# A change to a kernel

A Trainium2 kernel in raw Bass. Each change is traced through the code before it is run; then its result is given, and at the end why.

## The inputs

From the reference program:

~~~python
D_MODEL = 2048
BATCH = 1
SEQ = 256
DEPTH = 1
HEAD_DIM = 128
N_HEADS_A = 4
N_HEADS_B = 4
N_HEADS_D = 4
DIFF_DIM = HEAD_DIM // 2
CONV_CH = 512
CONV_K = 3
IDX_HEADS = 4
IDX_DIM = 64
TOPK_MAX = 256
MIX_W = 512
N_BRANCH = 4
D_FF = 4 * D_MODEL
N_BUCKETS = 32
MAX_DIST = 128
Q_BLOCK = 128
EPS = 1e-6
NEG = -1e30
IDX_SCALE = (IDX_DIM ** -0.5) * (IDX_HEADS ** -0.5)
IN_SIZES = (
    N_HEADS_A * HEAD_DIM, N_HEADS_A * HEAD_DIM, N_HEADS_A * HEAD_DIM,
    IDX_HEADS * IDX_DIM, IDX_DIM, IDX_HEADS,
    N_HEADS_B * HEAD_DIM, N_HEADS_B * HEAD_DIM, N_HEADS_B * HEAD_DIM,
    CONV_CH, CONV_CH, CONV_CH,
    N_HEADS_D * HEAD_DIM, N_HEADS_D * HEAD_DIM, N_HEADS_D * HEAD_DIM,
    N_HEADS_D,
)
D_IN = sum(IN_SIZES)
kernel_name = "hybrid_gated_dsa_diff_conv_fox"
_drawn_inputs = setup_inputs
def setup_inputs(seed: int = 0) -> dict:
    key = jax.random.key(seed)
    ks = jax.random.split(key, 24)
    n = lambda k, shape, s: jax.random.normal(k, shape, jnp.float32) * s
    D = D_MODEL
    return {
        "x": n(ks[0], (BATCH, SEQ, D), 1.0),
        "c": n(ks[1], (BATCH, D), 1.0),
        "w_ada": n(ks[2], (DEPTH, D, 6 * D), 0.5 * D ** -0.5),
        "b_ada": n(ks[3], (DEPTH, 6 * D), 0.02),
        "g_norm1": 1.0 + n(ks[4], (DEPTH, D), 0.05),
        "w_in": n(ks[5], (DEPTH, D, D_IN), D ** -0.5),
        "b_f": 2.0 + n(ks[6], (DEPTH, N_HEADS_D), 0.1),
        "conv_w": n(ks[7], (DEPTH, CONV_K, CONV_CH), CONV_K ** -0.5),
        "lam": n(ks[8], (DEPTH, 4, DIFF_DIM), 0.1),
        "g_subln": 1.0 + n(ks[9], (DEPTH, HEAD_DIM), 0.05),
        "rel_bias": n(ks[10], (N_BUCKETS, N_HEADS_A + N_HEADS_B), 0.5),
        "w_gate": n(ks[11], (DEPTH, D, N_BRANCH * D), D ** -0.5),
        "b_gate": n(ks[12], (DEPTH, N_BRANCH * D), 0.02),
        "w_branch": n(ks[13], (DEPTH, N_BRANCH, MIX_W, D), MIX_W ** -0.5),
        "w_o": n(ks[14], (DEPTH, D, D), D ** -0.5),
        "g_norm2": 1.0 + n(ks[15], (DEPTH, D), 0.05),
        "w_ff1": n(ks[16], (DEPTH, D, D_FF), D ** -0.5),
        "w_ff2": n(ks[17], (DEPTH, D_FF, D), D_FF ** -0.5),
        "g_final": 1.0 + n(ks[18], (D,), 0.05),
    }
def setup_inputs(seed=0):
    import zlib
    import numpy as np
    out = dict(_drawn_inputs(seed))
    spreads = {}
    factors = {'b_f': 64.0, 'lam': 4.81, 'g_subln': 7.835, 'b_gate': 8.0, 'g_norm2': 3.254}
    for name, (base, spread) in spreads.items():
        noise = np.random.default_rng([zlib.crc32(name.encode()), seed]).standard_normal(out[name].shape)
        drawn = base * np.exp(spread * noise) if base else spread * noise
        out[name] = __import__('jax').numpy.asarray(drawn.astype(out[name].dtype))
    for name, factor in factors.items():
        out[name] = (out[name] * factor).astype(out[name].dtype)
    return out
~~~

## The kernel

This version passes the check below. Parts that the changes do not touch are left out, as marked.

~~~python
import math
from contextlib import ExitStack
import concourse.bass as bass
from concourse import mybir
F32 = mybir.dt.float32
F32R = mybir.dt.float32r
ALU = mybir.AluOpType
ACT = mybir.ActivationFunctionType
AX_X = mybir.AxisListType.X
P = 128
D = 2048
SEQ = 256
NT = SEQ // P
KT = D // P
NB = 512
DB = D // NB
# ... lines 17 to 28 left out
LOG_COLS = P + SEQ
# ... lines 30 to 48 left out
MOD_BLOCKS = 4 * D // MOD_W
MOD_STEPS = MOD_BLOCKS * KT
ROUNDS = ["h0", "h1", "h2", "h3", "mod0", "idx_T", "idx_dots", "A_qk", "A_dots", "B_qk", "A_pT", "A_y",
          "B_dots0", "B_dots1", "mod1", "B_pT", "C_T", "B_o", "D_sums", "D_qk", "D_dots", "mod2",
# ... lines 53 to 55 left out
HI_ROUNDS = [r for r in ROUNDS if r[0] in "hmn" and len(r) == 2 or r in ("A_y", "B_y", "D_y")]
MISC, QA, KA, VA, QB, KB, VB, BG, CG, XIN = range(10)
QD, KD, VD = QA, KA, VA
# ... lines 59 to 63 left out
        self.eng, self.sem, self.base, self.n = eng, sem, 0, 0
# ... lines 65 to 83 left out
def build(nc, stream, mod_stream, bias_rows, x_in, c_cols, conv_cols, lam, g_subln, tab, b_f, mod_bias, g_norm1, g_norm2, g_final, out):
    base = (nc.sbuf_base + 31) // 32 * 32
    K = 1024
# ... lines 87 to 93 left out
    sq_junk = at("sq_junk", 48 * K, [P, D])
    Z = 80 * K
# ... lines 96 to 127 left out
    x1 = at("x1", Z + 15 * K, [P, NT, D])
    sh1 = at("sh1", Z + 31 * K, [P, D])
    gs1 = at("gs1", Z + 39 * K, [P, D])
# ... lines 131 to 139 left out
    merged = at("merged", Z + 43 * K, [P, NT, D])
    y_hi = at("y_hi", Z + 59 * K, [P, 4, NH, SEQ], F32R)
    y_lo = at("y_lo", Z + 75 * K, [P, 4, NH, SEQ], F32R)
    Bm = at("Bm", Z + 91 * K, [P, 2 * NH, SEQ])
    qkT = at("qkT", Z + 99 * K, [P, 2, NH, SEQ])
    pr = at("pr", Z + 107 * K, [P, NH, LOG_COLS])
    pr2 = at("pr2", Z + 113 * K, [P, NH, LOG_COLS])
# ... lines 147 to 157 left out
    x3 = at("x3", Z + 15 * K, [P, NT, D])
    gt1b = at("gt1b", Z + 31 * K, [P, D])
    a_hi = at("a_hi", Z + 59 * K, [P, KT, SEQ], F32R)
    a_lo = at("a_lo", Z + 75 * K, [P, KT, SEQ], F32R)
    gs2 = at("gs2", Z + 91 * K, [P, D])
    sh2b = at("sh2b", Z + 107 * K, [P, D])
    gt2b = at("gt2b", Z + 31 * K, [P, D])
    gnb = at("gnb", Z + 115 * K, [P, D])
    h2 = at("h2", Z + 43 * K, [P, NT, D])
    dist_d = nc.dram_tensor("dist_d", (8, LOG_COLS), F32, kind="Internal")
    mods_d = nc.dram_tensor("mods_d", (MOD_BLOCKS, 2, NB), F32, kind="Internal")
    x_v = x_in.rearrange("(t p) d -> p t d", p=P)
    out_v = out.rearrange("(t p) d -> p t d", p=P)
    SMALL_LOADS = 6
    OUT_PARTS = [(t, slice(k * D // 2, (k + 1) * D // 2)) for t in range(NT) for k in range(2)]
    def bcast_rows(ap, n=P):
        return ap.partition_broadcast(n)
    with ExitStack() as ctx:
        def sem(name):
            return ctx.enter_context(nc.semaphore(name))
        ps = ctx.enter_context(nc.psum_tensor("ps", [P, 2, NT, NB], F32))
        aux = ctx.enter_context(nc.psum_tensor("aux", [P, 4, NB], F32))
        loaded = [sem(f"loaded{i}") for i in range(RING)]
        hi_ready = sem("hi_ready")
        lo_ready = sem("lo_ready")
        used = sem("used")
        evacuated = sem("evacuated")
        aux_full = sem("aux_full")
        aux_free = sem("aux_free")
        aux_hi = sem("aux_hi")
        brow_in = [sem("brow_in0"), sem("brow_in1")]
        brow_used = sem("brow_used")
        consts = sem("consts")
        small_in = sem("small_in")
        x_loaded = sem("x_loaded")
        c_ready = sem("c_ready")
        cb_ready = sem("cb_ready")
        sumsq = sem("sumsq")
        root = sem("root")
        var_ready = sem("var_ready")
        h_ready = sem("h_ready")
        mod_in = [sem(f"mod_in{i}") for i in range(4)]
        mod_in2 = [sem(f"mod_late_in{i}") for i in range(2)]
        mod_used = sem("mod_used")
        acc_ready = sem("acc_ready")
        row_out = sem("row_out")
        c_in = sem("c_in")
        dist_ready = sem("dist_ready")
        dist_out = sem("dist_out")
        steps_in = sem("steps_in")
        bias_full = sem("bias_full")
        bias_turned = sem("bias_turned")
        bm_ready = sem("bm_ready")
        lam_sum = sem("lam_sum")
        lam_exp = sem("lam_exp")
        score_ready = sem("score_ready")
        score_masked = sem("score_masked")
        neg_max = sem("neg_max")
        exps = sem("exps")
        p_ready = sem("p_ready")
        u_ready = sem("u_ready")
        yc_raw = sem("yc_raw")
# ... lines 220 to 246 left out
        def _(sp):
            def load(g, slot, first=False):
                if not first:
# ... lines 250 to 286 left out
        def _(pe):
            def products(dst, acts, kt, t, slot, j, first, last, one_tile=False):
                a_h, a_l = (a[:, kt:kt + 1].to_broadcast([P, P]) if one_tile else a[:, kt, t * P:(t + 1) * P] for a in acts)
                wh, wl = (w[:, slot, j * NB:(j + 1) * NB] for w in (w_hi, w_lo))
                pe.matmul(dst, a_h, wh, start=first, stop=False)
# ... lines 292 to 330 left out
            def mod_sum(d, halves=False):
                open_aux(f"mod{d}", halves)
                pe.wait_ge(mod_used, 1 + KT * (d + 1))
                ones = triones[:, SEQ - 1:SEQ].to_broadcast([P, P])
                for k in range(2):
                    mm = pe.matmul(aux[:, 2 + k, :], ones, acc[:, k * NB:(k + 1) * NB], start=True, stop=True)
                mm.then_inc(aux_full, 1)
            def heads_T(name, first, second):
                open_aux(name)
                v = aux[:, :, :].rearrange("p (q b) (h s) -> p q (b h) s", q=2, s=SEQ)
                for q, slot in enumerate((first, second)):
                    for h in range(NH):
                        for t in range(NT):
                            mm = T(v[:, q, h, t * P:(t + 1) * P], proj[:, slot, t, h * HD:(h + 1) * HD])
                mm.then_inc(aux_full, 1)
            def scores(name, rows_of, keys_of):
                open_aux(name)
                for h in range(NH):
                    q, k = rows_of(h), keys_of(h)
                    pe.matmul(aux[:, h, 0:P], q[:, 0:P], k[:, 0:P], start=True, stop=True)
                    mm = pe.matmul(aux[:, h, P:LOG_COLS], q[:, P:SEQ], k, start=True, stop=True)
                mm.then_inc(aux_full, 1)
            def probs_T(name):
                open_aux(name)
                for h in range(NH):
                    for b in range(3):
                        mm = T(aux[:, h, b * P:(b + 1) * P], pr[:, h, b * P:(b + 1) * P])
                mm.then_inc(aux_full, 1)
            def values_T(name, slot, halves=False):
                open_aux(name, halves)
                v = aux[:, 0:2, :].rearrange("p b (h s) -> p (b h) s", s=SEQ)
                for h in range(NH):
                    pe.matmul(v[:, h, :], proj[:, slot, 0, h * HD:(h + 1) * HD], pT[:, h, 0:SEQ],
                              start=True, stop=False)
                    mm = pe.matmul(v[:, h, P:SEQ], proj[:, slot, 1, h * HD:(h + 1) * HD], pT[:, h, SEQ:LOG_COLS],
                                   start=False, stop=True)
# ... lines 367 to 378 stand in the diff
            mm.then_inc(bias_full, 1)
            pe.wait_ge(bias_turned, 1)
            block_T(x1, "h", 0, (h_ready, 1))
            unit(6, 0, cb, 6 * UC, **ada)
            block_T(x1, "h", 1, (h_ready, 2))
            unit(7, 1, cb, 7 * UC, **ada)
            block_T(x1, "h", 2, (h_ready, 3))
            def late_blocks(src, rnd, ready):
                return {0: (lambda: taken(rnd + "0"),),
                        2: (lambda: block_T(src, rnd, 2, ready(2)), lambda: taken(rnd + "1")),
                        4: (lambda: block_T(src, rnd, 3, ready(3)), lambda: taken(rnd + "2")),
                        6: (lambda: taken(rnd + "3"),)}
            unit(V_WIN, 0, hT, G_WIN, before={
                0: (lambda: taken("h0"),), 2: (lambda: taken("h1"),),
                4: (lambda: block_T(x1, "h", 3, (h_ready, 4)), lambda: taken("h2")), 6: (lambda: taken("h3"),)})
            with pe.Fori(0, 2) as i:
                pair_of_units(V_WIN + 1 + 2 * i, 1, hT, G_WIN + UC + 2 * UC * i)
            def idx_T():
                open_aux("idx_T")
                vi = aux[0:IDX_DIM, :, :].rearrange("p b (k s) -> p (b k) s", s=SEQ)
                for h in range(NH + 1):
                    for t in range(NT):
                        mm = T(vi[:, h, t * P:(t + 1) * P], proj[:, MISC, t, h * IDX_DIM:(h + 1) * IDX_DIM])
                mm.then_inc(aux_full, 1)
# ... lines 403 to 406 left out
            def diff_dots(half):
                lo = half * DD
                scores(f"B_dots{half}", lambda h: qkT[lo:lo + DD, 0, h, :], lambda h: qkT[lo:lo + DD, 1, h, :])
            def weights_T(name, n):
                pe.wait_ge(p_ready, n)
                probs_T(name)
            def conv_T():
                pe.wait_ge(u_ready, 1)
                heads_T("C_T", CG, BG)
            def diff_values():
                open_aux("B_o")
                vo = aux[:, 0:2, :].rearrange("p t (h d) -> p t h d", h=NH)
                for h in range(NH):
                    v0, v1 = (proj[:, VB, t, h * HD:(h + 1) * HD] for t in range(NT))
                    pe.matmul(vo[:, 0, h, :], pT[:, h, 0:P], v0, start=True, stop=True)
                    pe.matmul(vo[:, 1, h, :], pT[:, h, P:SEQ], v0, start=True, stop=False)
                    mm = pe.matmul(vo[:, 1, h, :], pT[:, h, SEQ:LOG_COLS], v1, start=False, stop=True)
                mm.then_inc(aux_full, 1)
            def forget_T():
                pe.wait_ge(evacuated, V_WIN + 12)
                heads_T("D_qk", QD, KD)
            def forget_sums():
                pe.wait_ge(ls_ready, 1)
                open_aux("D_sums")
                vf = aux[:, 0:2, :].rearrange("p b (h s) -> p (b h) s", s=SEQ)
                for h in range(NH):
                    pe.matmul(vf[:, h, :], lsig[:, 0, h:h + 1].to_broadcast([P, P]), triones[:, :],
                              start=True, stop=False)
                    pe.matmul(vf[:, h, P:SEQ], lsig[:, 1, h:h + 1].to_broadcast([P, P]), triones[:, 0:P],
                              start=False, stop=True)
                pe.matmul(aux[:, 2, 0:NH], triones[:, 0:P], lsig[:, 0, :], start=True, stop=True)
                pe.matmul(aux[:, 2, NH:2 * NH], triones[:, P:SEQ], lsig[:, 0, :], start=True, stop=False)
                pe.matmul(aux[:, 2, NH:2 * NH], triones[:, 0:P], lsig[:, 1, :], start=False, stop=True)\
                    .then_inc(aux_full, 1)
# ... lines 441 to 450 stand in the diff
            for u in range(5, WIN_UNITS):
                unit(V_WIN + u, u % 2, hT, G_WIN + u * UC, before=mixer_steps.get(u, {}))
            mod_sum(2)
            def gate_stage(m):
                yT = (y_hi[:, MIXERS[m]], y_lo[:, MIXERS[m]])
                g0, v0 = G_GATE + m * DB * (UC + BC), V_GATE + m * 2 * DB
                with pe.Fori(0, DB // 2) as i:
                    for b in range(2):
                        g = g0 + (2 * i + b) * (UC + BC)
                        v = v0 + 2 * (2 * i + b)
                        unit(v, 1, hT, g, slot0=b * (UC + BC))
                        if b == 0:
                            if m == 0:
                                pe.wait_ge(yc_ready, 1)
                            else:
                                taken({1: "A_y", 2: "B_y", 3: "D_y"}[m])
                        unit(v + 1, 0, yT, g + UC, slot0=b * (UC + BC) + UC, n=BC)
            gate_stage(0)
            mod_sum(3)
            weights_T("D_pT", 3)
            gate_stage(1)
            mod_sum(4)
            pe.wait_ge(yb_ready, 1)
            open_aux("B_y", halves=True)
# ... lines 475 to 480 left out
            mod_sum(5)
            values_T("D_y", VD, halves=True)
            gate_stage(3)
            mod_sum(6)
# ... lines 485 to 490 left out
            mod_sum(7)
# ... lines 492 to 503 left out
            def group(q, first=False):
                v, g = V_FF + 2 * DB * q, G_FF + 2 * DB * UC * q
                for j in range(DB):
                    before = {3: (lambda: hidden_T(q, j - 1),)} if j else late_h2 if first else {}
                    unit(v + j, (1 + j) % 2, hT, g + j * UC, before=before)
                v, g = v + DB, g + DB * UC
                stands = lambda n: pe.wait_ge(aux_free, len(ROUNDS) + 4 * q + n)
                for j in range(DB):
                    before = {} if j else {0: (lambda: stands(3),), 3: (lambda: hidden_T(q, DB - 1),),
                                           6: (lambda: stands(4),)}
                    unit(v + j, (1 + j) % 2, aT, g + j * UC, before=before)
            group(0, True)
            with pe.Fori(1, FF_GROUPS) as q:
                group(q)
        @block.scalar
        def _(act):
            link = Links(act, act_step)
            def split(g, slot):
                act.wait_ge(loaded[slot], (g - slot) * 4 + 16)
                if not (isinstance(g, int) and g < RING):
                    act.wait_ge(used, g - RING + 1)
                act.activation(w_hi[:, slot, :], raw[:, slot, :], ACT.Copy).then_inc(hi_ready, 1)
            def ahead(g, slot0=0, n=UC, before={}, last=False):
                for c in range(n):
                    for step in before.get(c, ()):
                        step()
                    if not (last and c >= n - RING):
                        split(g + RING + c, (slot0 + c) % RING)
            act.dma_start(cc[:, 0, :], c_cols).then_inc(c_in, 16)
            act.wait_ge(c_in, 16)
# ... lines 534 to 551 stand in the diff
            auxw = aux[:, :, :].rearrange("p b n -> p (b n)")
            aux8 = aux[:, :, :].rearrange("p b (k s) -> p (b k) s", s=SEQ)
            aux4 = aux[:, 0:2, :].rearrange("p b (h s) -> p (b h) s", s=SEQ)
            def hi_from_aux(dst, src, name):
                act.wait_ge(aux_full, RND[name] + 1)
                act.activation(dst, src, ACT.Copy).then_inc(aux_hi, 1)
            def block_hi(rnd, n):
                hi_from_aux(act_hi[:, 4 * n:4 * n + 4, :], aux8[:, 4 * (n % 2):4 * (n % 2) + 4, :], f"{rnd}{n}")
            def take_aux(dst, src, name, func=ACT.Copy):
                act.wait_ge(aux_full, RND[name] + 1)
                act.activation(dst, src, func).then_inc(aux_free, 1)
            def take_qk(name):
                take_aux(qkT[:, :, :, :].rearrange("p q h s -> p (q h s)"), auxw, name)
            def take_pT(name):
                take_aux(pT[:, :, :], aux[:, :, 0:LOG_COLS], name)
            def take_mod(d):
                if d:
                    act.wait_ge(row_out, 16 * d)
                act.wait_ge(aux_full, RND[f"mod{d}"] + 1)
                act.activation(mod_lines[32:33, :], aux[32:33, 2, :], ACT.Copy)
                act.activation(mod_lines[64:65, :], aux[64:65, 3, :], ACT.Copy).then_inc(aux_free, 1)
                act.wait_ge(aux_free, RND[f"mod{d}"] + 1)
                act.dma_start(mods_d.ap()[d], mod_lines[32:65:32, :]).then_inc(row_out, 16)
            def exps_of(buf, c, n, heads):
                act.wait_ge(neg_max, n)
                for h in heads:
                    for t, (c0, c1) in enumerate(((0, P), (P, LOG_COLS))):
                        act.activation(buf[:, h, c0:c1], buf[:, h, c0:c1], ACT.Exp, bias=nmax[:, c, t, h:h + 1],
                                       accum_out=esum[:, c, t, h:h + 1]).then_inc(exps, 1)
# ... lines 581 to 583 left out
            ahead(6 * UC)
            block_hi("h", 1)
            ahead(7 * UC)
            block_hi("h", 2)
            def log_f():
                act.wait_ge(f_abs, 1)
                link(act.activation(lsig2[:, :, :], lsig2[:, :, :], ACT.Exp, scale=-1.0))
                act.activation(lsig2[:, :, :], lsig2[:, :, :], ACT.Ln, bias=1.0).then_inc(f_log, 1)
            def conv_hi():
                act.wait_ge(yc_raw, 1)
                act.activation(y_hi[:, 2, :, :], pr[:, :, 0:SEQ], ACT.Copy).then_inc(yc_hi, 1)
            def norm_root():
                act.wait_ge(yb_var, 1)
                act.activation(rec[:, 1, :, :], rec[:, 0, :, :], ACT.Sqrt).then_inc(yb_root, 1)
            G = G_WIN
            ahead(G, before={4: (lambda: block_hi("h", 3),)})
            with act.Fori(0, 2) as i:
                for b in range(2):
                    ahead(G + UC + (2 * i + b) * UC)
            first, second = (0, 1), (2, 3)
            mixer_steps = {
                5: {0: (lambda: take_mod(0),), 1: (lambda: take_aux(iqT[:, :, :], aux8[0:IDX_DIM, 0:NH + 1, :], "idx_T"),),
                    3: (lambda: take_aux(pr[:, :, :], aux[:, :, 0:LOG_COLS], "idx_dots", ACT.Relu),),
                    5: (lambda: take_qk("A_qk"),)},
# ... lines 608 to 623 stand in the diff
                act.wait_ge(used, G + (u + 1) * UC)
                act.wait_ge(evacuated, V_WIN + u)
                act.activation(proj[:, (0, QA, KA, VA, QB, KB, VB, BG, CG, XIN, QD, KD, VD)[u]], ps[:, u % 2],
                               ACT.Copy).then_inc(evacuated, 1)
            def gate_stage(m):
                g0 = G_GATE + m * DB * (UC + BC)
                with act.Fori(0, DB // 2) as i:
                    for b in range(2):
                        g, s = g0 + (2 * i + b) * (UC + BC), b * (UC + BC)
                        ahead(g, s)
                        act.wait_ge(evacuated, V_GATE + 2 * (m * DB + 2 * i + b) + 1)
# ... lines 635 to 640 stand in the diff
            gate_stage(1)
            take_mod(4)
            hi_from_aux(y_hi[:, 1, :, :], aux4, "B_y")
            gate_stage(2)
            take_mod(5)
            hi_from_aux(y_hi[:, 3, :, :], aux4, "D_y")
            gate_stage(3)
            take_mod(6)
            for n in range(2):
                block_hi("m", n)
            def squares(n, added):
                act.wait_ge(x_added, added)
                for t in range(NT):
                    sq = act.activation(h2[:, t, n * NB:(n + 1) * NB], x3[:, t, n * NB:(n + 1) * NB], ACT.Square,
                                        accum_out=ss4[:, t, n:n + 1])
                sq.then_inc(squared, 1)
            def squares_last(n, added):
                act.activation(spare[:, :], rstd[:, 0:1], ACT.Sqrt)
                squares(n, added)
            def late_hi(rnd):
                return {2: (lambda: block_hi(rnd, 2),), 4: (lambda: block_hi(rnd, 3),)}
            for n in range(DB):
                ahead(G_WO + n * UC, before={} if n else late_hi("m"))
                (squares if n < DB - 1 else squares_last)(n, n + 1)
            norm_root_of(2)
            take_mod(7)
# ... lines 667 to 671 left out
            def hidden_hi(q, j):
                act.wait_ge(aux_full, len(ROUNDS) + 4 * q + j + 1)
                act.activation(a_hi[:, 4 * j:4 * j + 4, :], aux4, ACT.Copy).then_inc(aux_hi, 1)
# ... lines 675 to 692 left out
        def _(dve):
# ... lines 694 to 716 left out
            def next_block(d):
                dve.wait_ge(acc_ready, d)
            def lo_from_aux(dst, src, hi, name):
                dve.wait_ge(aux_hi, HI_ROUNDS.index(name) + 1)
                dve.tensor_tensor(dst, src, hi.bitcast(F32), ALU.subtract).then_inc(aux_free, 1)
            aux8 = aux[:, :, :].rearrange("p b (k s) -> p (b k) s", s=SEQ)
            aux4 = aux[:, 0:2, :].rearrange("p b (h s) -> p (b h) s", s=SEQ)
            def block_lo(rnd, n):
                lo_from_aux(act_lo[:, 4 * n:4 * n + 4, :], aux8[:, 4 * (n % 2):4 * (n % 2) + 4, :],
# ... lines 726 to 748 left out
                link(dve.tensor_scalar(nlam[:, :], nlam[:, :], -LAM_INIT, None, ALU.add))
            def mean_squares():
                dve.tensor_scalar(ss[:, :], ss[:, :], 1.0 / D, EPS, ALU.mult, ALU.add).then_inc(var_ready, 1)
            def inverse_root(n):
                dve.wait_ge(root, n)
                link(dve.reciprocal(rstd[:, :], rstd[:, :]))
            def first_means():
                dve.wait_ge(sumsq, NT)
                mean_squares()
            def evac_begin(v_end):
                dve.wait_ge(used, v_end)
            def norm_mult(dst, src, n, scale):
                col = slice(n * NB, (n + 1) * NB)
                for t in range(NT):
                    link.step(dve.scalar_tensor_tensor(dst[:, t, col], src[:, t, col], rstd[:, t:t + 1],
                                                       scale[:, col], ALU.mult, ALU.mult))
            def norm_shift(dst, n, shift):
                col = slice(n * NB, (n + 1) * NB)
                link.wait()
                dve.tensor_tensor(dst[:, :, col], dst[:, :, col], wide(shift[:, col], NT), ALU.add)\
                    .then_inc(h_ready, 1)
            def ada_evac(u, dst, i):
                b = u % 2 if isinstance(u, int) else None
                dve.wait_ge(brow_in[b], 16 * i + 16)
                dve.tensor_tensor(dst, ps[:, b, 0, :], brow[:, b, :], ALU.add).then_inc(evacuated, 1)
# ... lines 774 to 780 stand in the diff
                evac_begin((u + 1) * UC)
                ada_evac(u, sh1[:, u * NB:(u + 1) * NB], u // 2)
            def scale_block(n):
                dve.wait_ge(evacuated, DB + n + 1)
                col = slice(n * NB, (n + 1) * NB)
                link(dve.scalar_tensor_tensor(gs1[:, col], zt[:, 0, 0, :], 1.0, gs1[:, col], ALU.add, ALU.mult))
            def h_block(n):
# ... lines 788 to 794 stand in the diff
                evac_begin((u + 1) * UC)
                ada_evac(u, zt[:, 0, 0, :], u // 2)
            def softmax_max(buf, c):
                link.step(dve.tensor_reduce(nmax[:, c, 0, :], buf[:, :, 0:P], AX_X, ALU.max, negate=True))
                dve.tensor_reduce(nmax[:, c, 1, :], buf[:, :, P:LOG_COLS], AX_X, ALU.max, negate=True)\
                    .then_inc(neg_max, 1)
            def weigh(buf, r, last=None):
                for t, (c0, c1) in enumerate(((0, P), (P, LOG_COLS))):
                    f = r[:, t, :].unsqueeze(2).to_broadcast([P, NH, c1 - c0])
                    ins = dve.tensor_tensor(buf[:, :, c0:c1], buf[:, :, c0:c1], f, ALU.mult)
                    if t == 0 or last is None:
                        link.step(ins)
                if last is not None:
                    ins.then_inc(last, 1)
            def logits(buf, scale, head0, name):
                dve.wait_ge(aux_full, RND[name] + 1)
                link.step(dve.scalar_tensor_tensor(buf[:, :, 0:P], aux[:, :, 0:P], scale,
                                                   Bm[:, head0:head0 + NH, P:SEQ], ALU.mult, ALU.add))
                dve.scalar_tensor_tensor(buf[:, :, P:LOG_COLS], aux[:, :, P:LOG_COLS], scale,
                                         Bm[:, head0:head0 + NH, :], ALU.mult, ALU.add).then_inc(aux_free, 1)
                link.wait()
                dve.wait_ge(aux_free, RND[name] + 1)
            ahead(G_WIN, before={**h_block(DB - 1), 4: (lambda: block_lo("h", 3),)})
            evac_begin(G_WIN + UC)
# ... lines 819 to 833 left out
            def index_scores():
                dve.wait_ge(aux_free, RND["idx_dots"] + 1)
                for t, (c0, c1) in enumerate(spans):
                    link.step(dve.tensor_scalar(score[:, c0:c1], pr[:, 0, c0:c1], iws[:, t, 0:1], 0.0,
                                                ALU.mult, ALU.add))
                link.wait()
                for h in range(1, NH):
                    for t, (c0, c1) in enumerate(spans):
                        ins = dve.scalar_tensor_tensor(score[:, c0:c1], pr[:, h, c0:c1], iws[:, t, h:h + 1],
# ... lines 843 to 860 left out
            def sparse_logits():
                dve.wait_ge(bm_ready, 1)
                logits(pr, HD ** -0.5, 0, "A_dots")
                for t, (c0, c1) in enumerate(spans):
                    link.step(dve.tensor_tensor(pr[:, :, c0:c1], pr[:, :, c0:c1],
                                                selm[:, c0:c1].unsqueeze(1).to_broadcast([P, NH, c1 - c0]), ALU.add))
                link.wait()
                softmax_max(pr, 0)
            def softmax_end(n):
                dve.wait_ge(exps, n * NT * NH)
                link(dve.reciprocal(rec[:, 0, :, :], esum[:, 0, :, :]))
                weigh(pr, rec[:, 0], p_ready)
            def log_forget():
# ... lines 874 to 876 left out
            def diff_logits(c, buf):
                logits(buf, DD ** -0.5, NH, f"B_dots{c}")
                softmax_max(buf, c)
            def diff_weights0():
                dve.wait_ge(exps, 2 * NT * NH)
                link(dve.reciprocal(rec[:, 0, :, :], esum[:, 0, :, :]))
                weigh(pr, rec[:, 0])
            def diff_weights1():
# ... lines 885 to 887 left out
                weigh(pr2, rec[:, 1])
                link.wait()
                dve.tensor_tensor(pr[:, :, :], pr[:, :, :], pr2[:, :, :], ALU.add).then_inc(p_ready, 1)
            def diff_norm():
                dve.wait_ge(aux_free, RND["B_o"] + 1)
# ... lines 893 to 907 left out
            def conv_tap(d):
                if d == 0:
                    dve.wait_ge(aux_free, RND["C_T"] + 1)
                for k in range(NH):
                    if d == 0:
                        ins = dve.tensor_scalar(pr[:, k, 0:SEQ], qkT[:, 0, k, :], convw[:, k, 2:3], None, ALU.mult)
                    else:
                        ins = dve.scalar_tensor_tensor(pr[:, k, d:SEQ], qkT[:, 0, k, 0:SEQ - d],
                                                       convw[:, k, 2 - d:3 - d], pr[:, k, d:SEQ], ALU.mult, ALU.add)
                    link.step(ins)
                link.wait()
            def conv_end():
                dve.tensor_tensor(pr[:, :, 0:SEQ], pr[:, :, 0:SEQ], qkT[:, 1, :, :], ALU.mult).then_inc(yc_raw, 1)
            def conv_lo():
                dve.wait_ge(yc_hi, 1)
                dve.tensor_tensor(y_lo[:, 2, :, :], pr[:, :, 0:SEQ], y_hi[:, 2, :, :].bitcast(F32), ALU.subtract)\
                    .then_inc(yc_ready, 1)
            def forget_terms():
                dve.wait_ge(aux_full, RND["D_sums"] + 1)
                link(dve.tensor_scalar(Ftok[:, :, :].rearrange("p t h -> p (t h)"), aux[:, 2, 0:2 * NH], 1.0, None,
                                       ALU.mult))
                for h in range(NH):
                    for t, (c0, c1) in enumerate(spans):
                        ins = dve.tensor_scalar(pr[:, h, c0:c1], aux4[:, h, 0:c1 - c0], -1.0, Ftok[:, t, h:h + 1],
                                                ALU.mult, ALU.add)
                        if (h, t) == (NH - 1, 1):
                            ins.then_inc(aux_free, 1)
                        else:
                            link.step(ins)
            def forget_logits():
                link.wait()
                dve.wait_ge(aux_free, RND["D_sums"] + 1)
                dve.wait_ge(dm_ready, 1)
                dve.wait_ge(aux_full, RND["D_dots"] + 1)
                link.step(dve.scalar_tensor_tensor(pr[:, :, 0:P], aux[:, :, 0:P], HD ** -0.5, pr[:, :, 0:P],
                                                   ALU.mult, ALU.add))
                dve.scalar_tensor_tensor(pr[:, :, P:LOG_COLS], aux[:, :, P:LOG_COLS], HD ** -0.5,
                                         pr[:, :, P:LOG_COLS], ALU.mult, ALU.add).then_inc(aux_free, 1)
                link.wait()
                dve.wait_ge(aux_free, RND["D_dots"] + 1)
                softmax_max(pr, 0)
            mixer_steps = {
                5: {0: (lambda: next_block(1),), 1: (small_inputs,), 4: (index_scores,), 6: (lambda: top8(0),),
# ... lines 951 to 967 stand in the diff
                with dve.Fori(0, DB // 2) as i:
                    for b in range(2):
                        n = 2 * i + b
                        g, s = g0 + n * (UC + BC), b * (UC + BC)
                        ahead(g, s, after=mod_steps(3 * KT + 4 * (m * DB + n), 8 * i + 4 * b, m > 1))
                        evac_begin(g + UC)
                        dve.wait_ge(brow_in[b], (ADA_UNITS + m * DB) * 8 + 16 * i + 16)
                        dve.tensor_tensor(zt[:, 0], ps[:, 1], wide(brow[:, b, :], NT), ALU.add).then_inc(evacuated, 1)
                        ahead(g + UC, s + UC, BC)
                        evac_begin(g + UC + BC)
                        dve.wait_ge(gate_ready, m * DB + n + 1)
                        col = bass.ts(n, NB)
                        if m == 0:
                            dve.tensor_tensor(merged[:, :, col], ps[:, 0], zt[:, 0], ALU.mult).then_inc(evacuated, 1)
                        else:
                            dve.tensor_tensor(zt[:, 0], ps[:, 0], zt[:, 0], ALU.mult).then_inc(evacuated, 1)
                            dve.wait_ge(evacuated, V_GATE + 2 * (m * DB + n) + 2)
                            if m > 1:
                                dve.wait_ge(merged_ready, (m - 2) * DB + n + 1)
                            dve.tensor_tensor(merged[:, :, col], merged[:, :, col], zt[:, 0], ALU.add)\
                                .then_inc(merged_ready, 1)
            gate_stage(0)
            next_block(4)
            gate_stage(1)
            next_block(5)
            lo_from_aux(y_lo[:, 1, :, :], aux4, y_hi[:, 1, :, :], "B_y")
            gate_stage(2)
            next_block(6)
            lo_from_aux(y_lo[:, 3, :, :], aux4, y_hi[:, 3, :, :], "D_y")
            gate_stage(3)
            next_block(7)
# ... lines 999 to 1012 left out
            for n in range(DB):
                g = G_WO + n * UC
                def residual(n=n):
                    evac_begin(G_WO + (n + 1) * UC)
                    dve.wait_ge(*((x_added, n) if n else (x_in_again, 32)))
                    add_to_x(V_WO + n, slice(n * NB, (n + 1) * NB), (n + 1) % 2, 0, gt1b)
# ... lines 1019 to 1025 left out
            inverse_root(2)
# ... lines 1027 to 1033 left out
            def hidden_lo(q, j):
                dve.wait_ge(aux_hi, len(HI_ROUNDS) + 4 * q + j + 1)
                dve.tensor_tensor(a_lo[:, 4 * j:4 * j + 4, :], aux4, a_hi[:, 4 * j:4 * j + 4, :].bitcast(F32),
                                  ALU.subtract).then_inc(aux_free, 1)
            def ff_group(q, start=False, last=False):
# ... lines 1039 to 1045 left out
                for j in range(DB):
# ... lines 1047 to 1051 left out
                    add_to_x(v + j, slice(j * NB, (j + 1) * NB), (1 + j) % 2, j % 2, gt2b,
# ... lines 1053 to 1059 left out
            inverse_root(3)
# ... lines 1061 to 1065 left out
        def _(pool):
            link = Links(pool, pool_step)
            for dst, src in ((mod_lines[0:2 * MOD_BLOCKS, :], mod_bias), (convw[:, :, :], conv_cols), (tabT[:, :], tab),
                             (bf[:, :], bcast_rows(b_f[0:1, :])), (gsub[:, :], bcast_rows(g_subln[0:1, :])),
                             (lamb[:, :, :].rearrange("p a d -> p (a d)"), bcast_rows(lam[0:1, :]))):
                pool.dma_start(dst, src).then_inc(small_in, 16)
            link(pool.memset(ident[:, :], 0.0))
            pool.affine_select(out=ident[:, :], in_=ident[:, :], compare_op=ALU.not_equal, fill=1.0, base=0,
                               pattern=[[-1, P]], channel_multiplier=1).then_inc(consts, 1)
            link(pool.memset(mirror[:, :], 0.0))
            pool.affine_select(out=mirror[:, :], in_=mirror[:, :], compare_op=ALU.not_equal, fill=1.0, base=1 - P,
                               pattern=[[1, P]], channel_multiplier=1).then_inc(consts, 1)
            link(pool.memset(triones[:, :], 1.0))
            pool.affine_select(out=triones[:, :], in_=triones[:, :], compare_op=ALU.is_ge, fill=0.0, base=0,
                               pattern=[[1, SEQ]], channel_multiplier=-1).then_inc(consts, 1)
            def bias_of(r):
                return bcast_rows(bias_rows[bass.ds(r, 1), :])
            for b in range(2):
                pool.dma_start(brow[:, b, :], bcast_rows(bias_rows[b:b + 1, :])).then_inc(brow_in[b], 16)
# ... lines 1085 to 1113 left out
            pool.wait_ge(consts, 1)
# ... lines 1115 to 1130 left out
            def mod_of(r):
                return bcast_rows(mods_d.ap()[2 * r:2 * r + 2].rearrange("d h n -> (d h n)").unsqueeze(0))
# ... lines 1133 to 1137 left out
            causal(pr[:, :, 0:P], pr[:, :, P:LOG_COLS], [[0, NH]], dm_ready)
# ... lines 1139 to 1147 left out
            pool.dma_start(x3[:, :, :], x_v).then_inc(x_in_again, 16)
# ... lines 1149 to 1153 left out
            pool.dma_start(gnb[:, :], bcast_rows(g_norm2[0:1, :])).then_inc(scale_in, 16)
# ... lines 1155 to 1158 left out
            pool.dma_start(gnb[:, :], bcast_rows(g_final[0:1, :])).then_inc(gfin_in, 16)
# ... lines 1160 to 1165 left out
def kernel(**inputs):
# ... lines 1167 to 1174 left out
    pad = np.zeros((D, NB - IK0 - IDX_DIM - 2 * NH), w_in.dtype)
    w_ada, b_ada = i["w_ada"][0], i["b_ada"][0]
    stream = [tiles(w_ada[:, :2 * D])]
    stream += [tiles(np.concatenate([iq, ik, iw, fd, pad], axis=1))]
    stream += [tiles(w) for w in (qa, ka, va, qb, kb, vb, bg, cg, xin, qd, kd, vd)]
    for m in MIXERS:
        gate = tiles(i["w_gate"][0][:, m * D:(m + 1) * D]).reshape(DB, UC, P, CK * NB)
# ... lines 1182 to 1184 left out
    for q in range(FF_GROUPS):
        stream += [tiles(i["w_ff1"][0][:, q * D:(q + 1) * D]), tiles(i["w_ff2"][0][q * D:(q + 1) * D, :])]
    stream = np.concatenate(stream, axis=0)
    b_gate = i["b_gate"][0].reshape(4, DB, NB)
    arrays = {
        "stream": stream,
        "mod_stream": np.ascontiguousarray(w_ada[:, 2 * D:].reshape(KT, P, MOD_BLOCKS, MOD_W).transpose(2, 0, 1, 3))
        .reshape(MOD_STEPS, P, MOD_W),
        "bias_rows": np.concatenate([b_ada[:2 * D].reshape(-1, NB)] + [b_gate[m] for m in MIXERS], axis=0),
# ... lines 1194 to 1200 left out
        "mod_bias": b_ada[2 * D:].reshape(2 * MOD_BLOCKS, NB),
        "g_norm1": i["g_norm1"].reshape(1, D),
        "g_norm2": i["g_norm2"].reshape(1, D),
        "g_final": i["g_final"].reshape(1, D),
# ... lines 1205 to 1208 left out
    args.append(nc.dram_tensor("out_x", (SEQ, D), F32, kind="ExternalOutput").ap())
    build(nc, *args)
    r = run_bass_kernel_spmd(nc, [{f"in_{k}": a for k, a in arrays.items()}], core_ids=[0])
    return r.results[0]["out_x"].reshape(1, SEQ, D)
~~~

## The check

Each version is built for the chip and then run in the instruction-level simulator with its race detector on. The run must end, and the outputs must be finite and agree with the reference within bounds. A version can fail by a data race, a semaphore race, a deadlock, NaN or inf, wrong values, a read of memory that it has not written, or a refusal by the build. The simulator fills memory that was never written with NaN and refuses most reads of bytes that still belong to an earlier tile.

## Change 1, to the kernel above

~~~diff
--- before.py
+++ after.py
@@ -367,12 +367,12 @@
                 mm.then_inc(aux_full, 1)
             cb = (csil_hi, csil_lo)
             hT = (act_hi, act_lo)
-            pe.wait_ge(consts, 3)
             pe.wait_ge(cb_ready, 1)
             ada = dict(tiles=1, one_tile=True)
             pair_of_units(0, 0, cb, 0, **ada)
             with pe.Fori(1, 3) as i:
                 pair_of_units(2 * i, 0, cb, 2 * UC * i, **ada)
+            pe.wait_ge(consts, 3)
             pe.wait_ge(steps_in, 16)
             for b in range(4):
                 mm = pe.matmul(aux[:, b, :], mirror[:, :], steps[:, 2 * b:2 * b + 2, :], start=True, stop=True)
@@ -441,10 +441,10 @@
             mixer_steps = {
                 5: {0: (lambda: mod_sum(0),), 1: (idx_T,), 3: (idx_dots,), 5: (lambda: heads_T("A_qk", QA, KA),)},
                 7: {0: (lambda: qk_dots("A_dots"),), 2: (lambda: heads_T("B_qk", QB, KB),)},
-                8: {0: (lambda: weights_T("A_pT", 1),), 2: (lambda: values_T("A_y", VA),),
-                    4: (lambda: diff_dots(0),), 6: (lambda: diff_dots(1),)},
-                9: {0: (lambda: mod_sum(1),), 6: (lambda: weights_T("B_pT", 2),)},
-                10: {1: (conv_T,), 4: (diff_values,)},
+                8: {1: (lambda: weights_T("A_pT", 1),), 3: (lambda: values_T("A_y", VA),),
+                    5: (lambda: diff_dots(0),), 7: (lambda: diff_dots(1),)},
+                9: {0: (lambda: mod_sum(1),), 7: (lambda: weights_T("B_pT", 2),)},
+                10: {2: (conv_T,), 4: (diff_values,)},
                 11: {4: (forget_sums,)},
                 12: {1: (forget_T,), 3: (lambda: qk_dots("D_dots"),)},
             }
@@ -534,18 +534,25 @@
             act.activation(cc[:, 1, :], cc[:, 0, :], ACT.Sigmoid).then_inc(c_ready, 1)
             for s in range(RING):
                 split(s, s)
-            act.dma_start(x1[:, :, :], x_v).then_inc(x_loaded, 16)
-            act.dma_start(gs1[:, :], bcast_rows(g_norm1[0:1, :])).then_inc(x_loaded, 16)
+            def load_x(t, k):
+                half = slice(k * D // 2, (k + 1) * D // 2)
+                act.dma_start(x1[:, t, half], x_v[:, t, half]).then_inc(x_loaded, 16)
+            def load_g(k):
+                half = slice(k * D // 2, (k + 1) * D // 2)
+                act.dma_start(gs1[:, half], bcast_rows(g_norm1[0:1, half])).then_inc(x_loaded, 16)
             def lambda_exp():
                 act.wait_ge(lam_sum, 1)
                 act.activation(lsum[:, 2:4], lsum[:, 0:2], ACT.Exp).then_inc(lam_exp, 1)
             def x_squares(t):
-                act.wait_ge(*((sumsq, t) if t else (x_loaded, 32)))
+                act.wait_ge(*((sumsq, t) if t else (x_loaded, 16 * 4)))
                 act.activation(sq_junk[:, :], x1[:, t, :], ACT.Square, accum_out=ss[:, t:t + 1]).then_inc(sumsq, 1)
             def norm_root_of(n):
                 act.wait_ge(var_ready, n)
                 act.activation(rstd[:, :], ss[:, :], ACT.Sqrt).then_inc(root, 1)
-            norm_steps = {1: {4: (lambda_exp,)}, 2: {0: (lambda: x_squares(0),), 4: (lambda: x_squares(1),)},
+            norm_steps = {0: {0: (lambda: load_x(0, 0),), 4: (lambda: load_x(0, 1),)},
+                          1: {0: (lambda: load_x(1, 0),), 4: (lambda: load_x(1, 1), lambda_exp)},
+                          2: {0: (lambda: load_g(0),), 3: (lambda: load_g(1),), 4: (lambda: x_squares(0),),
+                              7: (lambda: x_squares(1),)},
                           3: {3: (lambda: norm_root_of(1),)}}
             for u in range(6):
                 ahead(u * UC, before=norm_steps.get(u, {}))
@@ -608,16 +615,15 @@
                 6: {0: (log_f,)},
                 7: {2: (lambda: take_qk("B_qk"),), 3: (lambda: exps_of(pr, 0, 1, first),),
                     5: (lambda: exps_of(pr, 0, 1, second),)},
-                8: {0: (lambda: take_pT("A_pT"),), 2: (lambda: hi_from_aux(y_hi[:, 0, :, :], aux4, "A_y"),),
-                    5: (lambda: exps_of(pr, 0, 2, first),), 7: (lambda: exps_of(pr, 0, 2, second),)},
-                9: {0: (lambda: take_mod(1), lambda: exps_of(pr2, 1, 3, first)),
-                    1: (lambda: exps_of(pr2, 1, 3, second),), 6: (lambda: take_pT("B_pT"),)},
-                10: {1: (lambda: take_qk("C_T"),),
+                8: {1: (lambda: take_pT("A_pT"),), 3: (lambda: hi_from_aux(y_hi[:, 0, :, :], aux4, "A_y"),),
+                    6: (lambda: exps_of(pr, 0, 2, first),), 7: (lambda: exps_of(pr, 0, 2, second),)},
+                9: {0: (lambda: take_mod(1),), 1: (lambda: exps_of(pr2, 1, 3, first),),
+                    2: (lambda: exps_of(pr2, 1, 3, second),), 7: (lambda: take_pT("B_pT"),)},
+                10: {2: (lambda: take_qk("C_T"),),
                      4: (lambda: take_aux(ob[:, :, :, :].rearrange("p t h d -> p (t h d)"), auxw[:, 0:NT * NB],
-                                          "B_o"),), 7: (norm_root,)},
-                11: {2: (conv_hi,)},
-                12: {1: (lambda: take_qk("D_qk"),), 5: (lambda: exps_of(pr, 0, 4, first),),
-                     6: (lambda: exps_of(pr, 0, 4, second),)},
+                                          "B_o"),)},
+                11: {0: (norm_root,), 2: (conv_hi,)},
+                12: {1: (lambda: take_qk("D_qk"),), 7: (lambda: exps_of(pr, 0, 4, first),)},
             }
             for u in range(5, WIN_UNITS):
                 ahead(G + u * UC, before=mixer_steps.get(u, {}))
@@ -635,6 +641,7 @@
                         act.activation(zt[:, 0], zt[:, 0], ACT.Sigmoid).then_inc(gate_ready, 1)
                         ahead(g + UC, s + UC, BC)
             take_mod(2)
+            exps_of(pr, 0, 4, second)
             gate_stage(0)
             take_mod(3)
             take_pT("D_pT")
@@ -774,7 +781,7 @@
             norm_steps = {
                 1: {0: (lambda_sums,), **{2 + k: (lambda k=k: distance_bias(k),) for k in range(4)}, 6: (distance_end,)},
                 2: {2: (lambda_end,)},
-                3: {0: (first_means,), 4: (lambda: inverse_root(1),)},
+                3: {1: (first_means,), 5: (lambda: inverse_root(1),)},
             }
             for u in range(DB):
                 ahead(u * UC, before=norm_steps.get(u, {}))
@@ -788,7 +795,7 @@
                 low = ((lambda: block_lo("h", n - 1)),) if n else ()
                 return {0: (lambda: scale_block(n),), 1: (lambda: norm_mult(x1, x1, n, gs1),),
                         2: (lambda: norm_shift(x1, n, sh1),), 3: low}
-            dve.wait_ge(x_loaded, 32)
+            dve.wait_ge(x_loaded, 16 * 6)
             for n in range(DB):
                 u = DB + n
                 ahead(u * UC, before=h_block(n - 1) if n else {})
@@ -951,17 +958,18 @@
                     7: (lambda: top8(1),)},
                 6: {**{c: (lambda c=c: top8(c + 2),) for c in range(6)}, 6: (select,)},
                 7: {0: (sparse_logits,), 7: (lambda: softmax_end(1),)},
-                8: {1: (log_forget,), 2: (lambda: lo_from_aux(y_lo[:, 0, :, :], aux4, y_hi[:, 0, :, :], "A_y"),),
-                    4: (lambda: diff_logits(0, pr),), 6: (lambda: diff_logits(1, pr2),)},
-                9: {0: (lambda: next_block(2),), 3: (diff_weights0,), 4: (diff_weights1,)},
+                8: {1: (log_forget,), 3: (lambda: lo_from_aux(y_lo[:, 0, :, :], aux4, y_hi[:, 0, :, :], "A_y"),),
+                    5: (lambda: diff_logits(0, pr),), 7: (lambda: diff_logits(1, pr2),)},
+                9: {0: (lambda: next_block(2),), 2: (diff_weights0,), 4: (diff_weights1,)},
                 10: {0: (conv_input,), 2: (lambda: conv_tap(0),), 3: (lambda: conv_tap(1),),
                      4: (lambda: conv_tap(2), conv_end), 6: (diff_norm,)},
                 11: {1: (diff_scale,), 3: (conv_lo,), 5: (forget_terms,)},
-                12: {4: (forget_logits,), 7: (lambda: softmax_end(4),)},
+                12: {4: (forget_logits,)},
             }
             for u in range(5, WIN_UNITS):
                 ahead(G_WIN + u * UC, before=mixer_steps[u], after=mod_steps(4 * (u - 1), 4 * (u - 1) % KT))
             next_block(3)
+            softmax_end(4)
             dve.wait_ge(evacuated, V_GATE)
             def gate_stage(m):
                 g0 = G_GATE + m * DB * (UC + BC)
~~~

### Trace

1. The hunks in order.
 - PE start: `pe.wait_ge(consts, 3)` moves below the first ada products.
 - PE `mixer_steps`: units 8, 9 and 10 shift by one chunk (aux rounds A_pT, A_y, B_dots0, B_dots1, B_pT, C_T).
 - ScalarE loads: two DMAs into x1 and gs1 become four quarter loads of x1 and two half loads of gs1, all on `x_loaded`. The wait becomes `16 * 4`, and `norm_steps` place the loads in units 0 to 2.
 - ScalarE `mixer_steps`: matching shifts. `norm_root` goes to unit 11. The second half of the D exps moves behind `take_mod(2)`.
 - VectorE `norm_steps`: `first_means` to 3:1 and `inverse_root(1)` to 3:5. The wait before the h blocks becomes `16 * 6`.
 - VectorE `mixer_steps`: matching shifts. `softmax_end(4)` goes behind `next_block(3)`.

2. PE `consts`. Are ident, mirror or triones read before the moved wait? `products` reads the activations `cb` and the weights `w_hi`/`w_lo`, and `cb_ready` still stands first. The first constant in the shown order is `mirror` in the steps matmul, behind the moved wait. triones in `mod_sum` comes later on the same queue. This closes.

3. Operands of the loads. `x1[:, t, half]` with halves 0:1024 and 1024:2048 is [128, 1024], and `x_v[:, t, half]` has the same shape. t and k cover all four quarters. `gs1[:, half]` is [128, 1024] from a broadcast of one row. These are plain F32 copies on the ScalarE queue, which is legal. Nothing is left uncovered. What earlier data shares those SBUF ranges stands in left-out lines, and the loads are now later than they were.

4. Counts on `x_loaded`. Six DMAs of 16 give 96. VectorE's `dve.wait_ge(x_loaded, 16 * 6)` needs all six, so its reads of gs1 and x1 are covered whatever order they land in. The other waiter is ScalarE: `act.wait_ge(*((sumsq, t) if t else (x_loaded, 16 * 4)))`. Is 64 reached only by the four x quarters?

5. ScalarE order by hand, from `norm_steps`:
 - unit 0 chunk 0 issues x(0,0), and chunk 4 issues x(0,1);
 - unit 1 chunk 0 issues x(1,0), and chunk 4 issues x(1,1), then `lambda_exp`;
 - unit 2 chunk 0 issues `load_g(0)`, and chunk 3 issues `load_g(1)`;
 - unit 2 chunk 4 runs `x_squares(0)`.

 So when the wait for 64 is met in program order, all six DMAs have been issued and up to 96 increments can be on their way. No wait on `x_loaded` stands between x(1,1) and the g loads.

6. Can the g loads fill the count? The Trainium skill's DMA page says a DMA spreads over up to 16 engines that finish independently, completion is not FIFO per issuing engine, and two DMAs in flight on one semaphore can let a wait pass before the earlier one has landed. Here 16 from g(0), 16 from g(1) and 32 from two x quarters also make 64. So do partial sums, such as 48 from three quarters, 8 from the last quarter and 8 from a g half. The Square `x1[:, t, :]` may then read a quarter that is still being written.

7. Does another wait order the x loads before the g loads? Between 1:4 and 2:4 ScalarE runs `lambda_exp` (waits `lam_sum`) and splits (wait `loaded[slot]` and `used`). Those concern other DMAs and engines, and none waits on the x loads. Elapsed time of several chunks makes an early pass unlikely in practice, but it is not an ordering. The former code had 32 increments in all and waited for all 32. This suspicion stands: different sets of increments can meet the wait.

8. `x_squares(1)` waits only `sumsq` 1, so it inherits the same weak guarantee for the t = 1 quarters.

9. Norm chain for deadlock. `first_means` at VectorE 3:1 waits `sumsq` 2, from ScalarE 2:7. `norm_root_of(1)` at ScalarE 3:3 waits `var_ready` 1, from VectorE 3:1. `inverse_root(1)` at 3:5 waits `root` 1, from ScalarE 3:3. Each waiter is at a later chunk than its producer, so there is no cycle.

10. Units 8 and 9.
 - PE 8:1 waits `p_ready` 1, from VectorE 7:7. ScalarE 8:1 empties A_pT, PE 8:3 makes A_y, and ScalarE and VectorE 8:3 take it.
 - PE 8:5 makes B_dots0, VectorE 8:5 turns it into logits (`neg_max` 2), and ScalarE 8:6 and 8:7 run eight exps to 16.
 - PE 8:7 makes B_dots1, and VectorE 8:7 takes it.
 - `take_mod(1)` and the pr2 exps follow at 9:0 to 9:2. `diff_weights0` at 9:2 waits 16, already due at 8:7. `diff_weights1` stands at 9:4, after the last pr2 exps at 9:2; its wait line is left out.
 - PE 9:7 waits `p_ready` 2, and ScalarE 9:7 takes B_pT.

 pr is rewritten at 8:5 only after `aux_full` of B_dots0, issued behind the A_pT transposes; the TensorE page says matmuls complete in program order. This closes.

11. Units 10 and 11. C_T at PE 10:2 is taken by ScalarE 10:2, and `conv_tap(0)` at VectorE 10:2 waits `aux_free` of C_T. B_o follows at 10:4, and `diff_norm` at 10:6 waits it. `norm_root` at ScalarE 11:0 precedes `diff_scale` at VectorE 11:1. No reversed order appears.

12. D softmax. `forget_logits` at VectorE 12:4 gives `neg_max` 4. ScalarE 12:7 runs heads 0 and 1, reaching `exps` 28, and the second half behind `take_mod(2)` reaches 32. `softmax_end(4)` waits 4 * 2 * 4 = 32. `take_mod(2)` needs PE's `mod_sum(2)`, which waits `mod_used` 49, fed by steps through unit 12, before VectorE reaches `softmax_end(4)`. PE needs `p_ready` 3 only after `gate_stage(0)`. No cycle is shown.

13. Weighing. The reordered pipeline steps trace clean. The fault is the ScalarE wait for 64 on a semaphore that six unordered DMAs raise to 96, with all six issued beforehand. It exists on every run as a missing order, even if the values usually come out right. The first report expected is a semaphore race on `x_loaded`; a data race on x1 is its near neighbour.

Verdict before the run: it fails with a semaphore race (chance of passing: 10 in 100).

### Result

The version failed with a semaphore race.

~~~text
SemaphoreRace: Activation (I-6741) waits for semaphore $116 x_loaded >= 64, which can be met by Activation (I-6672) (incremented it to 16), Activation (I-6685) (incremented it to 32), Activation (I-6698) (incremented it to 48), Activation (I-6711) (incremented it to 64) and also by Activation (I-6698) (incremented it to 48), Activation (I-6711) (incremented it to 64), Activation (I-6726) (incremented it to 80), Activation (I-6736) (incremented it to 96): on hardware the wait may pass after either.
~~~

## Trying a fix

Step 6 found this. I-6672, I-6685, I-6698 and I-6711 are the x quarters; I-6726 and I-6736, at 80 and 96, are the g halves. The second set replaces two quarters with both halves. Counting all six in `x_squares` leaves one possible set.

~~~diff
--- before.py
+++ after.py
@@ -545,5 +545,5 @@
                 act.activation(lsum[:, 2:4], lsum[:, 0:2], ACT.Exp).then_inc(lam_exp, 1)
             def x_squares(t):
-                act.wait_ge(*((sumsq, t) if t else (x_loaded, 16 * 4)))
+                act.wait_ge(*((sumsq, t) if t else (x_loaded, 16 * 6)))
                 act.activation(sq_junk[:, :], x1[:, t, :], ACT.Square, accum_out=ss[:, t:t + 1]).then_inc(sumsq, 1)
             def norm_root_of(n):
~~~

All six loads are issued by unit 2 chunk 3, before `x_squares(0)` at chunk 4, so 96 is reachable and needs every increment; VectorE already waits for the same total. The squares now also depend on gs1, but no load depends on the squares, so no cycle arises. The remaining risk is a second fault hidden behind the first, likely in left-out users of the ranges of x1 and gs1 or in the shifted mixer steps. Chance of passing: 85 in 100.

The patched version passed the check.

The run confirms that a wait for all six DMAs removes the race; the patched version was not run on a chip. It cures the fault with more order than needed: the squares read x1 alone, yet now also wait for gs1, so the overlap of `x_squares(0)` with the g loads is given up. A wait for 64 ahead of `load_g(0)` would also order the counts (not tried).

## Why change 1 failed

The deciding rule comes from the message and the DMA page: a wait below the total cannot tell which unordered DMAs filled it. An increment that the wait does not count is safe if it is ordered after the wait or after the counted ones; the g halves were ordered after neither. The parent kernel waited for 32, the sum of its two DMAs.

A chip could square x1 quarters that have not landed (not run).

The trace in hindsight. The verdict before the run was right. Step 5 decided it by listing all six issues before the wait, and step 6 drew the conclusion. Its sum, "16 from g(0), 16 from g(1) and 32 from two x quarters", is the alternative set in the message.

Step 12 rests on left-out bodies for `mod_used` reaching 49 (the body of `mod_steps`) and for `next_block(3)`'s `acc_ready`. Step 10 left the wait of `diff_weights1` open, and step 3 the earlier tenants of x1 and gs1. The patched version keeps those schedules and load positions, so under the checker these doubts are settled for the version as a whole. The data race on x1 that step 13 called a near neighbour would follow from the same wait; the message does not report it, and the patched version passed.

To carry over. When several DMAs raise one semaphore and a wait is set below the total, list every other DMA on it that is ordered neither after the wait nor after the increments that the wait counts. If such a DMA can help to make up the count, order it after the wait, wait for the full total, or give the needed DMAs a semaphore of their own.
